# A change to a kernel

A Trainium2 kernel in raw Bass. Each change is traced through the code before it is run; then its result is given, and at the end why.

## The inputs

From the reference program:

~~~python
D_MODEL = 1024
BATCH = 1
SEQ = 256
DEPTH = 2
CHUNK = 64
N_MIXERS = 2
RMS_EPS = 1e-6
SWA_WINDOW = 128
SWA_CHUNKS = SWA_WINDOW // CHUNK
A_HEADS = 16
A_KV_HEADS = 4
A_GROUP = A_HEADS // A_KV_HEADS
A_HEAD_DIM = 64
A_Q_DIM = A_HEADS * A_HEAD_DIM
A_KV_DIM = A_KV_HEADS * A_HEAD_DIM
A_QKV_DIM = A_Q_DIM + 2 * A_KV_DIM
B_QK_HEADS = 8
B_V_HEADS = 16
B_HEAD_DIM = 128
B_QK_DIM = B_QK_HEADS * B_HEAD_DIM
B_V_DIM = B_V_HEADS * B_HEAD_DIM
B_CONV_DIM = 2 * B_QK_DIM + B_V_DIM
B_IN_DIM = B_CONV_DIM + B_V_DIM + 2 * B_V_HEADS
CONV_WIDTH = 4
D_FF_DENSE = 2816
N_EXPERTS = 8
TOP_K = 2
D_FF_EXPERT = 3584
kernel_name = 'hybrid_swa_sink_gdn_moe_trunk'
_drawn_inputs = setup_inputs
def setup_inputs(seed: int = 0) -> dict:
    key = jax.random.key(seed)
    ks = jax.random.split(key, 24)
    n_a = (DEPTH + 1) // 2
    n_b = DEPTH // 2
    f32 = jnp.float32
    def w(k, shape, fan_in):
        return jax.random.normal(k, shape, f32) * (fan_in ** -0.5)
    dt = jnp.exp(jax.random.uniform(ks[9], (n_b, B_V_HEADS), f32, np.log(1e-3), np.log(1e-1)))
    return {
        'x': jax.random.normal(ks[0], (BATCH, SEQ, D_MODEL), f32),
        'norm_g': 1.0 + 0.02 * jax.random.normal(ks[1], (DEPTH, 2, D_MODEL), f32),
        'final_norm_g': 1.0 + 0.02 * jax.random.normal(ks[2], (D_MODEL,), f32),
        'attn_w_qkv': w(ks[3], (n_a, D_MODEL, A_QKV_DIM), D_MODEL),
        'attn_b_qkv': 0.02 * jax.random.normal(ks[4], (n_a, A_QKV_DIM), f32),
        'attn_sinks': 0.5 * jax.random.normal(ks[5], (n_a, A_HEADS), f32),
        'attn_w_o': w(ks[6], (n_a, A_Q_DIM, D_MODEL), A_Q_DIM),
        'dn_w_in': w(ks[7], (n_b, D_MODEL, B_IN_DIM), D_MODEL),
        'dn_conv_w': w(ks[8], (n_b, CONV_WIDTH, B_CONV_DIM), CONV_WIDTH),
        'dn_a_log': jnp.log(jax.random.uniform(ks[10], (n_b, B_V_HEADS), f32, 1.0, 16.0)),
        'dn_dt_bias': dt + jnp.log(-jnp.expm1(-dt)),
        'dn_norm_g': 1.0 + 0.02 * jax.random.normal(ks[11], (n_b, B_HEAD_DIM), f32),
        'dn_w_o': w(ks[12], (n_b, B_V_DIM, D_MODEL), B_V_DIM),
        'ffn_w_gate': w(ks[13], (n_a, D_MODEL, D_FF_DENSE), D_MODEL),
        'ffn_w_up': w(ks[14], (n_a, D_MODEL, D_FF_DENSE), D_MODEL),
        'ffn_w_down': w(ks[15], (n_a, D_FF_DENSE, D_MODEL), D_FF_DENSE),
        'moe_w_router': w(ks[16], (n_b, D_MODEL, N_EXPERTS), D_MODEL),
        'moe_w_gate': w(ks[17], (n_b, N_EXPERTS, D_MODEL, D_FF_EXPERT), D_MODEL),
        'moe_w_up': w(ks[18], (n_b, N_EXPERTS, D_MODEL, D_FF_EXPERT), D_MODEL),
        'moe_w_down': w(ks[19], (n_b, N_EXPERTS, D_FF_EXPERT, D_MODEL), D_FF_EXPERT),
    }
def setup_inputs(seed=0):
    import zlib
    import numpy as np
    out = dict(_drawn_inputs(seed))
    spreads = {}
    factors = {}
    for name, (base, spread) in spreads.items():
        noise = np.random.default_rng([zlib.crc32(name.encode()), seed]).standard_normal(out[name].shape)
        drawn = base * np.exp(spread * noise) if base else spread * noise
        out[name] = jnp.asarray(drawn.astype(out[name].dtype))
    for name, factor in factors.items():
        out[name] = (out[name] * factor).astype(out[name].dtype)
    return out
~~~

## The kernel

This version passes the check below. Parts that the changes do not touch are left out, as marked.

~~~python
from contextlib import ExitStack
import numpy as np
import concourse.bass as bass
from concourse import mybir
ALU = mybir.AluOpType
ACT = mybir.ActivationFunctionType
F32 = mybir.dt.float32
F32R = mybir.dt.float32r
I32 = mybir.dt.int32
U32 = mybir.dt.uint32
AX_X = mybir.AxisListType.X
P = 128
SEQ = 256
TB = SEQ // P
D = 1024
KT = D // P
# ... lines 17 to 32 left out
TILE, TILES = 32, 3
SLOTS = TILE * TILES
PASSES = -(-SEQ // SLOTS)
# ... lines 36 to 41 left out
def table():
    i, j = np.arange(P)[:, None], np.arange(P)[None, :]
    parts = {
        "ident": i == j,
        "tri": i <= j,
        "ones": (i >= 0) & (j >= 0),
        "iota": np.where(j < SLOTS, j, 1000) + 0 * i,
# ... lines 49 to 52 left out
    parts["iota32"] = j % TILE + 0 * i
    parts["dump"] = np.where(j < TILES, 4 * (2 * SEQ + TILE * j + i % TILE), 0) + i // TILE
    at, out = 0, []
# ... lines 56 to 60 left out
def alibi():
# ... lines 62 to 64 left out
    first = a.copy()
    first[:, :, :CHUNK] = -BIG
    return np.ascontiguousarray(np.stack([first, a]).astype(np.float32).reshape(2, P, PAIRS * P))
def trunk(nc, x, norm_g, final_norm_g, w_qkv, b_qkv, sinks, w_o, w_in, conv_w, a_log, dt_bias, dn_norm_g,
          dn_w_o, f_gate, f_up, f_down, w_router, e_gate, e_up, e_down, tab, ali, out):
    sems = {}
    psum = nc.alloc_psum_tensor("banks", [P, 8 * 512], F32)
    bank = [psum[:, n * 512:(n + 1) * 512] for n in range(8)]
    products = psum[:, 0:TILES * 512].rearrange("p (t c) -> p t c", t=TILES)
    base = (nc.sbuf_base + 63) // 64 * 64
    KB = 1024
    def at(name, n, kb, dt=F32, parts=P):
        return nc.alloc_sbuf_tensor_at(name, [parts, n], dt, offset=base + int(kb * KB))
# ... lines 78 to 83 left out
    X = at("X", TB * D, 112)[:, :].rearrange("p (b d) -> p b d", b=TB)
    tabs = at("tabs", 10 * P, 120)
    par = at("par", 964, 128)
    S = at("S", GH * BH, 131.875)[:, :].rearrange("p (h d) -> p h d", h=GH)
    W0 = 133.875
    squares = at("squares", TB * D, W0 + 4)[:, :].rearrange("p (b d) -> p b d", b=TB)
# ... lines 90 to 119 left out
    Ac = [at(f"Ac{n}", 8 * 64, W0 + kb)[:, :].rearrange("p (n f) -> p n f", n=8) for n, kb in enumerate((52, 54))]
    Ec = at("Ec", 8 * 64, W0 + 10)[:, :].rearrange("p (n f) -> p n f", n=8)
    Tc = at("Tc", GH * P, W0 + 8)[:, :].rearrange("p (h f) -> p h f", h=GH)
    Pc = at("Pc", GH * 64, W0 + 68)[:, :].rearrange("p (h f) -> p h f", h=GH)
# ... lines 124 to 134 stand in the diff
    scatter_rows = at("scatter_rows", TILES, W0 + 30.3125, I32)
    dest = at("dest", TB * TURNS, W0 + 30.5)[:, :].rearrange("p (b e) -> p b e", b=TB)
    tilerow = at("tilerow", TB * TURNS * 2 * TILES, W0 + 30.75)[:, :].rearrange("p (b e t) -> p b e t", b=TB, t=2 * TILES)
    over1, over2, pos32 = (at(n_, TB * (TURNS + 1), W0 + kb)[:, :].rearrange("p (b e) -> p b e", b=TB)
                           for n_, kb in (("over1", 32), ("over2", 32.25), ("pos32", 32.5)))
    h2_rows = nc.dram_tensor("h2_rows", [SEQ, D], F32).ap()
    y_rows = nc.dram_tensor("y_rows", [2 * SEQ + P, D], F32).ap()
    xg_rows = at("xg", KT * SLOTS, W0 + 22)
    xg = xg_rows[:, :].rearrange("p (t k s) -> p t k s", t=TILES, k=KT)
    ylast = at("ylast", TILES * 256, W0 + 26)
    yrow = at("yrow", TILES * 256, W0 + 33)
    zeros = at("zeros", D, W0 + 0)
    chosen = at("chosen", 2 * TB * D, W0 + 0)[:, :].rearrange("p (k b d) -> p k b d", k=2, b=TB)
    esil = at("esil", TILES * 512, W0 + 36)[:, :].rearrange("p (t c) -> p t c", t=TILES)
    ehid = at("ehid", TILES * 256, W0 + 57)
    ehT = [at(f"ehT{n}", TILES * 256, W0 + 60 + 3 * n) for n in range(2)]
    selr = at("selr", TB * TILES * P, W0 + 54)[:, :].rearrange("p (b t s) -> p b t s", b=TB, t=TILES)
    selTr = at("selTr", TB * TILES * P, W0 + 66)
    late = at("late", 2 * P, W0 + 70)
    iota32, dump = late[:, 0:P], late[:, P:P + 2 * TILES]
    hTf = at("hTf", KT * SEQ, W0 + 34)[:, :].rearrange("p (k t) -> p k t", k=KT)
    gain3 = at("gain3", D, W0 + 42)
    H3 = at("H3", TB * D, W0 + 46)[:, :].rearrange("p (b d) -> p b d", b=TB)
# ... lines 158 to 166 left out
    gcol = small(4 * KT)
# ... lines 168 to 172 left out
    wr = small(KT * NE)
# ... lines 174 to 183 left out
    own, earlier = ranks[:, 0:3 * NE], ranks[:, 3 * NE:6 * NE]
    wba = at("wba", KT * 2 * VH, W0 + 72.0 - 1)
# ... lines 186 to 188 left out
    grow = at("grow", P, 132.875, parts=4 * KT)
    def tb_(name):
        return tabs[:, TABLE[name]:TABLE[name] + P]
    ident = tb_("ident")
    with ExitStack() as ctx:
        def sem(name):
            if name not in sems:
                sems[name] = ctx.enter_context(nc.semaphore(name))
            return sems[name]
# ... lines 198 to 208 left out
        def rows(w, k0):
# ... lines 210 to 214 left out
        for c in range(4):
            rows(w_o, c * 256)
        P_FFN = len(panels)
        FCH = DFF // 256
        for c in range(FCH + 1):
# ... lines 220 to 222 left out
            if c:
                rows(f_down, (c - 1) * 256)
# ... lines 225 to 257 left out
        def expert_landed(n, done):
            r = n - P_MOE
            return landed[r % RING], done * (16 * EP // RING) + (dense_landed[r % RING] + 16 * (r // RING + 1))
# ... lines 261 to 299 left out
        def _(sp):
            x_rows = x[0].rearrange("(b p) d -> p b d", p=P)
            sp.dma_start(ident, tab[:, 0:P]).then_inc(ident_loaded, 16)
            sp.dma_start(X[:, :, 0:D // 2], x_rows[:, :, 0:D // 2]).then_inc(x_loaded, 16)
            sp.dma_start(grow[:, :], norm_g.rearrange("l n (k p) -> (l n k) p", p=P)).then_inc(sem("rows_loaded"), 16)
            sp.dma_start(cwrow[:, :], conv_w[0].rearrange("w (t c) -> (w t) c", c=P)).then_inc(sem("rows_loaded"), 16)
            sp.dma_start(X[:, :, D // 2:], x_rows[:, :, D // 2:]).then_inc(x_late, 16)
# ... lines 307 to 329 left out
            sp.dma_start(wr.rearrange("p (k e) -> p k e", k=KT), w_router[0].rearrange("(k p) e -> p k e", p=P)).then_inc(loads, 16)
# ... lines 331 to 387 left out
            sp.wait_ge(sem("h2_ready"), TB)
            sp.dma_start(gain3[:, :], final_norm_g.rearrange("(a d) -> a d", a=1).partition_broadcast(P)[:, 0]).then_inc(gain_loaded, 16)
            for b in range(TB):
                sp.wait_ge(sem("h_ready"), b + 1)
                sp.dma_start(out[0, b * P:(b + 1) * P, :], H3[:, b, :]).then_inc(sem("out_stored"), 16)
            sp.wait_ge(sem("out_stored"), 16 * TB)
        @block.gpsimd
        def _(pool):
# ... lines 396 to 468 left out
            pool.wait_ge(sem("h2_ready"), TB)
            pool.dma_start(h2_rows.rearrange("(b p) d -> p b d", p=P), H3).then_inc(sem("rows_gathered"), 16)
# ... lines 471 to 499 left out
        def _(act):
# ... lines 501 to 505 left out
            def hi(n, v):
# ... lines 507 to 509 left out
                if v == 0:
                    act.copy(whi[:, PANEL // 2:PANEL], raw[:, PANEL // 2:PANEL]).then_inc(hi_ready, 1)
                    return
                act.copy(slot(whi, n, SPLIT), slot(raw, n, RAW)).then_inc(hi_ready, 1)
# ... lines 514 to 530 left out
            act.copy(whi[:, 0:PANEL // 2], raw[:, 0:PANEL // 2]).then_inc(sem("first_half_hi"), 1)
# ... lines 532 to 537 left out
            act.copy(vsh[HD:P, 0, :], qkv[0:HD, 0, QKV - 256:])
            act.copy(vsh[0:HD, 1, :], qkv[HD:P, 0, QKV - 256:])
            act.copy(vsh[HD:P, 1, :], qkv[0:HD, 1, QKV - 256:]).then_inc(sem("vsh_ready"), 1)
            hi_panels.upto(4)
            def heads_sb(f0, f1, step):
                for f in range(f0, f1, step):
                    act.wait_ge(sem("head_psum"), f + 1)
                    act.copy(head_dst(f), head_src(f)).then_inc(sem("head_sb"), 1)
# ... lines 546 to 558 left out
            def probs_T(n):
# ... lines 560 to 562 left out
                for h in range(2):
                    i = act.copy(pT[:, 4 * h:4 * h + 4, :], bank[h].rearrange("p (j c) -> p j c", j=4))
                i.then_inc(sem("pT_ready"), 1)
            def attended_hi(n):
                act.wait_ge(sem("oT_psum"), n + 1)
                o_ = bank[2 + n % 2].rearrange("p (j t) -> p j t", j=PAIRS)
                act.copy(xhi[:, :].rearrange("p (j t) -> p j t", j=PAIRS)[:, :, n * CHUNK:(n + 1) * CHUNK], o_)\
# ... lines 570 to 587 left out
            for c in range(FCH + 1):
                if c < FCH:
# ... lines 590 to 597 left out
                    act.copy(hhi[:, :], bank[2]).then_inc(sem("hhi_ready"), 1)
# ... lines 599 to 601 left out
            act.copy(hhi[:, 0:256], wba[:, :]).then_inc(sem("wba_hi"), 1)
# ... lines 603 to 605 left out
            act.copy(hid[0:2 * VH, 0:SEQ], bank[4][0:2 * VH, 0:SEQ]).then_inc(sem("baT_ready"), 1)
# ... lines 607 to 616 left out
            def gate_sums():
                act.wait_ge(sem("gates_psum"), 3)
                act.activation(egc, bank[5][:, 0:32], ACT.Exp)
                act.copy(gc, bank[5][:, 0:32]).then_inc(sem("gate_act"), 1)
# ... lines 621 to 629 left out
            def outputs_hi(g):
                for f in range(2):
                    act.wait_ge(sem("on_psum"), 2 * g + f + 1)
                    act.copy(onhi[:, f * 512:(f + 1) * 512], bank[f]).then_inc(sem("onhi_ready"), 1)
# ... lines 634 to 640 left out
            for g in range(GROUPS):
# ... lines 642 to 661 left out
                for b in range(TB):
                    i = act.copy(qk[:, 4 * b:4 * b + 4, :], four(4 + b))
# ... lines 664 to 672 left out
                for b in range(TB):
                    i = act.copy(qkT[:, 4 * b:4 * b + 4, :], four(b))
                i.then_inc(sem("qkT_ready"), 1)
                act.wait_ge(sem("qdT_psum"), g + 1)
                for b in range(TB):
                    i = act.copy(qdecT[:, 4 * b:4 * b + 4, :], four(4 + b))
                i.then_inc(sem("qdT_ready"), 1)
                ahead(2)
                for lv in range(1, LEVELS):
                    u = g * (LEVELS - 1) + lv - 1
                    if lv < LEVELS - 1:
                        for q in range(2):
                            act.wait_ge(*((sem("TT_ready"), 4 * (u - 1) + 2 * q + 2) if lv > 1 else (sem("TT0_ready"), 2 * g + 2)))
                            for b in range(TB):
                                n_ = slice(4 * b + 2 * q, 4 * b + 2 * q + 2)
                                i = act.copy(of_blocks(Ec[:, n_, :], lv, None), of_blocks(TT[:, n_, :], lv, 0))
                            i.then_inc(sem("Ec_ready"), 1)
                    for q in range(2):
                        act.wait_ge(sem("T_psum"), 2 * u + q + 1)
                        act.copy(Tc[:, 2 * q:2 * q + 2, :], bank[q][:, 0:256].rearrange("p (h f) -> p h f", h=2))\
# ... lines 693 to 697 left out
                for b in range(TB):
                    i = act.copy(wT[:, 4 * b:4 * b + 4, :], four(4 + b))
                i.then_inc(sem("wT_ready"), 1)
                for b in range(TB):
                    act.wait_ge(sem("v_psum"), g * TB + b + 1)
                    act.copy(vnew, bank[2].rearrange("p (h d) -> p h d", h=GH)).then_inc(sem("v_ready"), 1)
# ... lines 704 to 709 left out
                        ahead(9)
            outputs_hi(GROUPS - 1)
            hi_panels.upto(P_MOE - 1)
# ... lines 713 to 735 stand in the diff
                act.copy(dst[:, 512:768], bank[5][:, 0:256]).then_inc(sem(name), 1)
            def body(it, last):
                def used(i):
# ... lines 739 to 741 left out
                if last:
                    act.wait_ge(sem("selT_psum"), 1)
                    act.copy(selTr[:, 0:512], bank[6])
                    act.copy(selTr[:, 512:768], bank[7][:, 0:256]).then_inc(sem("selT_ready"), 1)
                silu(used(G2 + 8), True)
                silu(used(G3 + 4), False)
                if last:
                    return
# ... lines 750 to 757 stand in the diff
            with act.Fori(0, final) as it:
                body(it, False)
            body(final, True)
# ... lines 761 to 764 left out
        def _(dve):
# ... lines 766 to 770 left out
            def lo(n, v):
                if v == 0:
                    h_ = slice(0, PANEL // 2)
                    dve.wait_ge(sem("first_half_hi"), 1)
                    dve.tensor_tensor(wlo[:, h_], raw[:, h_], whi[:, h_].bitcast(F32), ALU.subtract)\
                        .then_inc(sem("first_half_lo"), 1)
                    h_ = slice(PANEL // 2, PANEL)
                    dve.wait_ge(hi_ready, 1)
                    dve.tensor_tensor(wlo[:, h_], raw[:, h_], whi[:, h_].bitcast(F32), ALU.subtract).then_inc(lo_ready, 1)
                    return
                dve.wait_ge(hi_ready, v + 1)
                dve.tensor_tensor(slot(wlo, n, SPLIT), slot(raw, n, RAW), slot(whi, n, SPLIT).bitcast(F32),
                                  ALU.subtract).then_inc(lo_ready, 1)
            lo_panels = Split(lo)
            def split_lo(norm):
                for j in range(4):
                    dve.wait_ge(sem("xhi_ready"), 4 * norm + j + 1)
                    for k in range(2 * j, 2 * j + 2):
                        s_ = slice(k * SEQ, (k + 1) * SEQ)
                        i = dve.scalar_tensor_tensor(out=xlo[:, s_], in0=bank[j][:, k % 2 * SEQ:(k % 2 + 1) * SEQ],
                                                     scalar=gcol[:, norm * KT + k:norm * KT + k + 1],
                                                     in1=xhi[:, s_].bitcast(F32), op0=ALU.mult, op1=ALU.subtract)
# ... lines 793 to 805 left out
            dve.tensor_copy(convw, bank[4][:, 4 * KT:4 * KT + P])
            dve.tensor_copy(gcol, bank[4][:, 0:4 * KT]).then_inc(sem("gcol_ready"), 1)
            dve.wait_ge(sem("gcol_ready"), 1)
            split_lo(0)
            for c in range(3):
# ... lines 811 to 814 left out
                for b in range(TB):
                    s_ = slice(QKV_COLS[c], QKV_COLS[c] + 512)
# ... lines 817 to 827 left out
            def largest(n):
# ... lines 829 to 838 left out
                dve.tensor_tensor(es[n], sink8, mx[n], ALU.subtract).then_inc(sem("max_ready"), 1)
# ... lines 840 to 851 left out
            def attended_lo(n):
# ... lines 853 to 855 left out
                dve.tensor_tensor(x3, bank[2 + n % 2].rearrange("p (j t) -> p j t", j=PAIRS), h3, ALU.subtract)\
# ... lines 857 to 874 left out
            for c in range(FCH + 1):
                if c < FCH:
# ... lines 877 to 879 left out
                    for b in range(TB):
                        s_ = slice(b * 256, b * 256 + 256)
# ... lines 882 to 886 left out
                    dve.tensor_tensor(hlo[:, :], bank[2], hhi[:, :].bitcast(F32), ALU.subtract)\
# ... lines 888 to 892 left out
            dve.tensor_tensor(hlo[:, 0:256], wba[:, :], hhi[:, 0:256].bitcast(F32), ALU.subtract).then_inc(sem("wba_lo"), 1)
# ... lines 894 to 916 left out
            dve.tensor_tensor(etail, bank[5][:, 32:64], gc, ALU.subtract).then_inc(sem("gate_dve"), 1)
# ... lines 918 to 921 left out
            w3 = wr.rearrange("p (k e) -> p k e", k=KT)
            dve.tensor_tensor(w3, w3, gcol[:, 3 * KT:4 * KT].unsqueeze(2).broadcast_to([P, KT, NE]), ALU.mult)
# ... lines 924 to 930 left out
            def outputs_lo(g):
                for f in range(2):
                    dve.wait_ge(sem("onhi_ready"), 2 * g + f + 1)
                    s_ = slice(f * 512, (f + 1) * 512)
                    dve.tensor_tensor(onlo[:, s_], bank[f], onhi[:, s_].bitcast(F32), ALU.subtract).then_inc(sem("onlo_ready"), 1)
# ... lines 936 to 954 left out
            for g in range(GROUPS):
# ... lines 956 to 966 left out
                for b in range(TB):
                    col = gc[:, b * VH + g * GH:b * VH + g * GH + GH].unsqueeze(2).broadcast_to([P, GH, P])
                    i = dve.tensor_tensor(E[:, 4 * b:4 * b + 4, :], bank[b].rearrange("p (n f) -> p n f", n=4), col, ALU.subtract)
# ... lines 970 to 998 left out
                eye = ident.unsqueeze(1).broadcast_to([P, GH, P])
# ... lines 1000 to 1007 left out
                for b in range(TB):
                    dve.wait_ge(sem("TT0_psum"), 2 * g + b + 1)
                    dve.tensor_tensor(TT[:, 4 * b:4 * b + 4, :], eye, bank[b].rearrange("p (n f) -> p n f", n=4), ALU.subtract)\
                        .then_inc(sem("TT0_ready"), 1)
                ahead(2)
                for lv in range(1, LEVELS):
# ... lines 1014 to 1025 left out
                    for q in range(2):
                        dve.wait_ge(sem("dTT_psum"), 2 * u + q + 1)
                        for b in range(TB):
                            d_ = of_blocks(bank[2 + 2 * b + q][:, 0:128].rearrange("p (h f) -> p h f", h=2), lv, None)
                            t_ = of_blocks(TT[:, 4 * b + 2 * q:4 * b + 2 * q + 2, :], lv, 1)
                            dve.tensor_tensor(t_, t_, d_, ALU.subtract).then_inc(sem("TT_ready"), 1)
# ... lines 1032 to 1050 left out
            lo_panels.upto(P_MOE - 1)
            for h in range(2):
                add_outputs(GROUPS - 1, h, lambda b, h: 4 + 2 * b + h).then_inc(sem("x_ready"), 1)
            dve.wait_ge(sem("x_ready"), 6)
            for b in range(TB):
                i = dve.tensor_tensor_reduce(H3[:, b, :], X[:, b, :], X[:, b, :], 1.0, 0.0, ALU.mult, ALU.add, ms[:, b:b + 1])
            i.then_inc(sem("ms_ready"), 1)
            for h in range(2):
                i = dve.memset(bank[4 + h], 0.0)
            i.then_inc(sem("zeroed"), 1)
            dve.wait_ge(gain_loaded, 16)
            dve.wait_ge(sem("rs_ready"), 4 + 3 * GROUPS)
# ... lines 1063 to 1071 stand in the diff
                eT = ehT[0 if even else 1]
                dve.wait_ge(sem("esil_ready"), u + 1)
                if earlier_:
                    dve.wait_ge(sem("ehT_ready"), u)
                for s in range(2):
                    i = dve.tensor_tensor(ehid[64 * s:64 * s + 64, 0:TILES * n_ // 2].rearrange("p (t k j) -> p t k j", t=TILES, k=k_),
                                          by_row(products, s), by_row(esil, s), ALU.mult)
                i.then_inc(sem("ehid_ready"), 1)
                dve.wait_ge(sem("ehid_ready"), u + 1)
                dve.transpose(eT[:, 0:TILES * n_ // 2], ehid[:, 0:TILES * n_ // 2]).then_inc(sem("ehT_ready"), 1)
            def select(turn):
# ... lines 1083 to 1088 stand in the diff
                return i
            def select_last(turn):
                for b in range(TB):
                    for t in range(TILES):
                        i = dve.tensor_scalar(selr[:, b, t, :], iota32, float(TILE * t), pos[:, b, bass.ds(turn, 1)],
# ... lines 1094 to 1102 left out
            def body(it, last):
# ... lines 1104 to 1106 left out
                if not last:
                    dve.wait_ge(sem("numbers_read"), it + 1)
                    select32(it + 1).then_inc(sem("sel_ready"), 1)
                hidden(it * ECH + 2, True, True)
                if not last:
                    dve.wait_ge(sem("y_stored"), it * 48 + 112)
                    dve.tensor_copy(scatter_rows[:, :], next_rows[:, 0:TILES]).then_inc(sem("scatter_rows_ready"), 1)
                    dve.wait_ge(sem("scatter_rows_ready"), it + 2)
                    next_turn_rows(it + 1, it + 2).then_inc(sem("numbers_read"), 1)
# ... lines 1116 to 1124 stand in the diff
                hidden(it * ECH + 4, True, True)
            def next_turn_rows(turn, count):
                dve.wait_ge(sem("numbers_psum"), count)
                e_ = bank[6][:, 0:TURNS * 2 * TILES].rearrange("p (e t) -> p e t", t=2 * TILES)[:, bass.ds(turn, 1), :]
# ... lines 1129 to 1147 left out
            link(i)
            msk = own[:, 0:TB * NE]
            dve.tensor_tensor(earlier[:, NE:2 * NE], oh1[:, 0:NE], oh2[:, 0:NE], ALU.add)
            link(dve.tensor_tensor(msk, oh1, oh2, ALU.add))
# ... lines 1152 to 1165 stand in the diff
            dve.tensor_scalar(tmp8[:, 0:1], cnt, 2.0 * SLOTS + 0.5, 1.0, ALU.is_gt, ALU.mult)
            link(dve.tensor_scalar(cnt, cnt, float(SLOTS) + 0.5, 1.0, ALU.is_gt, ALU.mult))
# ... lines 1168 to 1173 stand in the diff
            link(dve.scalar_tensor_tensor(out=pos32, in0=over1, scalar=-float(TILE), in1=pos, op0=ALU.mult, op1=ALU.add))
            link(dve.scalar_tensor_tensor(out=pos32, in0=over2, scalar=-float(TILE), in1=pos32, op0=ALU.mult, op1=ALU.add))
            select32(0)
            link(dve.tensor_reduce(rowcol[:, 2:3], tb_("tri"), AX_X, ALU.add))
# ... lines 1178 to 1186 left out
            link(dve.scalar_tensor_tensor(out=dest, in0=dest, scalar=-2.0 * SEQ, in1=pos[:, :, 0:TURNS],
                                          op0=ALU.add, op1=ALU.subtract))
            lists = ((0, dest), (TILES, rowcol[:, 0:TB].unsqueeze(2).broadcast_to([P, TB, TURNS])))
            for t, rows_ in lists:
                dve.tensor_tensor(tilerow[:, :, :, t + 1], rows_, over1[:, :, 0:TURNS], ALU.mult)
                i = dve.tensor_tensor(tilerow[:, :, :, t + 2], rows_, over2[:, :, 0:TURNS], ALU.mult)
            link(i)
            for t, rows_ in lists:
                i = dve.tensor_tensor(tilerow[:, :, :, t], rows_, tilerow[:, :, :, t + 1], ALU.subtract)
            link(i)
            for t, rows_ in lists:
                i = dve.tensor_tensor(tilerow[:, :, :, t + 1], tilerow[:, :, :, t + 1], tilerow[:, :, :, t + 2], ALU.subtract)
            link(i)
            link(dve.tensor_copy(scatter_rows[:, :], dump[:, 0:TILES]))
# ... lines 1201 to 1205 left out
            for b in range(TB):
                e_ = slice(b * NE + NE - 1, b * NE + NE)
                i = dve.tensor_scalar(cmb[:, b:b + 1], oh1[:, e_], gt[:, b:b + 1], None, ALU.mult)
            link(i)
            for b in range(TB):
                e_ = slice(b * NE + NE - 1, b * NE + NE)
# ... lines 1212 to 1228 left out
            link(dve.tensor_tensor_reduce(H3[:, 1, :], X[:, 1, :], X[:, 1, :], 1.0, 0.0, ALU.mult, ALU.add, ms[:, 1:2]))
# ... lines 1230 to 1233 left out
            for b in range(TB):
                dve.scalar_tensor_tensor(out=H3[:, b, :], in0=X[:, b, :], scalar=rs[:, b:b + 1], in1=gain3[:, :],
                                         op0=ALU.mult, op1=ALU.mult).then_inc(sem("h_ready"), 1)
        @block.tensor
        def _(pe):
# ... lines 1239 to 1243 left out
            def xT(k, b):
                s_ = slice(k * SEQ + b * P, k * SEQ + (b + 1) * P)
# ... lines 1246 to 1248 left out
            def first_panel(outs):
                for k0 in (0, 2):
                    pe.wait_ge(*((lo_ready, 1) if k0 else (sem("first_half_lo"), 1)))
                    pe.wait_ge(sem("xlo_ready"), k0 // 2 + 1)
                    for b in range(TB):
                        for k in (k0, k0 + 1):
                            i = triple(outs[b], *xT(k, b), 0, slice(k * 512, (k + 1) * 512), k == 0, False)
                i.then_inc(panel_used, 1)
                return 1
            def wide_panel(n, half, outs):
# ... lines 1259 to 1261 left out
                for b in range(TB):
                    for k in range(4):
# ... lines 1264 to 1266 left out
                        i = triple(outs[b], *xT(kt, b), n, slice(k * 512, (k + 1) * 512), kt == 0, kt == KT - 1)
                i.then_inc(panel_used, 1)
                return n + 1
            def narrow_panel(n, outs, norm=None):
                use(n)
                for b in range(TB):
                    for k in range(KT):
                        if norm is not None and b == 0 and k % 2 == 0:
                            pe.wait_ge(sem("xlo_ready"), 4 * norm + k // 2 + 1)
                        i = triple(outs[b], *xT(k, b), n, slice(k * 256, (k + 1) * 256), k == 0, k == KT - 1)
                i.then_inc(panel_used, 1)
                return n + 1
            def row_half(n, b, lhs, first, last):
                use(n)
                for k in range(2):
                    for h in range(2):
                        i = triple(bank[4 + 2 * b + h], *lhs(k, b), n, slice(k * 1024 + h * 512, k * 1024 + (h + 1) * 512),
                                   first and k == 0, last and k == 1)
                return i
            def last_rows(n, lhs):
                use(n)
                for h in range(2):
                    for b in range(TB):
                        for k in range(2):
                            i = triple(bank[4 + 2 * b + h], *lhs(k, b), n, slice(k * 1024 + h * 512, k * 1024 + (h + 1) * 512),
# ... lines 1292 to 1299 left out
            def transposed(h_, norm):
                for j in range(4):
# ... lines 1302 to 1305 left out
                    for kk in range(2):
                        for b in range(TB):
                            k = 2 * j + kk
                            i = pe.transpose(bank[j][:, kk * SEQ + b * P:kk * SEQ + (b + 1) * P],
                                             h_[:, b, k * P:(k + 1) * P], ident)
                    i.then_inc(sem("hT_psum"), 1)
            def keep_clock(count, o_):
                for _ in range(count):
                    pe.matmul(o_, spare[:, 0:P], spare[:, :], start=True, stop=True)
            pe.wait_ge(sem("spare_ready"), 1)
            keep_clock(10, bank[7])
            pe.wait_ge(ident_loaded, 16)
            pe.wait_ge(sem("rows_loaded"), 32)
            pe.transpose(bank[4][:, 0:4 * KT], grow[:, :], ident[0:4 * KT, 0:4 * KT])
            pe.transpose(bank[4][:, 4 * KT:4 * KT + P], cwrow[:, :], ident).then_inc(sem("rows_psum"), 1)
            transposed(X, 0)
            keep_clock(12, bank[7])
            def heads_T(f0, f1):
                for f in range(f0, f1):
                    if f >= 4:
                        pe.wait_ge(sem("head_sb"), f - 3)
                    for m in range(2):
                        col = (HEADS + 2 * f + m) * HD if f < 2 else (2 * f - 4 + m) * HD
                        for b in range(TB):
                            i = pe.transpose(bank[f % 4][0:HD, m * SEQ + b * P:m * SEQ + (b + 1) * P],
                                             qkv[:, b, col:col + HD], ident)
# ... lines 1332 to 1484 left out
            def outputs_T(g):
                pe.wait_ge(sem("o_done"), TB * (g + 1))
                for f in range(2):
                    for kk in range(2):
                        for b in range(TB):
                            i = pe.transpose(bank[f][:, kk * SEQ + b * P:kk * SEQ + (b + 1) * P],
                                             group_part(g)[:, b, (2 * f + kk) * P:(2 * f + kk + 1) * P], ident)
                    i.then_inc(sem("on_psum"), 1)
            for i in range(12):
                if i == 4:
                    keep_clock(15, bank[0])
# ... lines 1496 to 1503 left out
            for g in range(GROUPS):
                done = [0]
                def filling(place):
                    for k in range(done[0], FILLED[g][place]):
# ... lines 1508 to 1515 left out
                    done[0] = max(done[0], FILLED[g][place])
                for half in range(2):
                    pe.wait_ge(sem(("prj_qk_ready", "prj_v_ready")[half]), g + 1)
                    for t in range(4 * half, 4 * half + 4):
                        src = (group_part(g), prj_v)[half]
                        for b in range(TB):
                            i = pe.transpose(conv_src(t)[:, b * P:(b + 1) * P], src[:, b, t % 4 * P:(t % 4 + 1) * P], ident)
                    i.then_inc(sem("ch_psum"), 1)
                filling(0)
                if g == GROUPS - 1:
                    pe.wait_ge(sem("z_scaled"), GROUPS)
                    keep_clock(5, bank[6])
# ... lines 1528 to 1530 left out
                if g == GROUPS - 1:
                    keep_clock(14, bank[6])
                pe.wait_ge(sem("convs_ready"), 2 * g + 1)
                for t in range(4):
                    for b in range(TB):
                        i = pe.transpose(bank[4 + b][:, t * P:(t + 1) * P], cvall[:, t, b * P:(b + 1) * P], ident)
# ... lines 1537 to 1545 left out
                for t in range(4):
                    for b in range(TB):
                        i = pe.transpose(bank[2 + b][:, t * P:(t + 1) * P], cvall[:, 4 + t, b * P:(b + 1) * P], ident)
# ... lines 1549 to 1552 left out
                for b in range(TB):
                    for t in range(4):
                        i = pe.transpose(bank[b][:, t * P:(t + 1) * P], qk[:, 4 * b + t, :], ident)
# ... lines 1556 to 1566 left out
                for m in range(8):
                    i = pe.transpose(bank[4 + m // 4][:, m % 4 * P:(m % 4 + 1) * P], qdec[:, m, :], ident)
                i.then_inc(sem("qdT_psum"), 1)
                filling(5)
                for b in range(TB):
                    pe.wait_ge(sem("T0_ready"), 2 * g + b + 1)
                    for h in range(GH):
                        i = pe.transpose(bank[b][:, h * P:(h + 1) * P], T[:, 4 * b + h, :], ident)
# ... lines 1575 to 1578 left out
                for lv in range(1, LEVELS):
                    u = g * (LEVELS - 1) + lv - 1
                    for q in range(2):
# ... lines 1582 to 1595 left out
                        for h in (2 * q, 2 * q + 1):
                            for b in range(TB):
                                i = pe.matmul(bank[q][64 * b:64 * b + 64, h % 2 * P:(h % 2 + 1) * P],
                                              (Ec if lv < LEVELS - 1 else TT)[:, 4 * b + h, 0:64], ident, start=True, stop=True)
                        i.then_inc(sem("T_psum"), 1)
                    filling(6 + lv)
                    for q in range(2):
                        pe.wait_ge(sem("P_ready"), 2 * u + q + 1)
                        pe.wait_ge(sem("T_ready"), 2 * u + q + 1)
                        for h in (2 * q, 2 * q + 1):
                            for b in range(TB):
                                k_ = slice(64 * b, 64 * b + 64)
# ... lines 1608 to 1639 left out
            keep_clock(14, bank[6])
            outputs_T(GROUPS - 1)
            keep_clock(4, bank[6])
# ... lines 1643 to 1647 left out
            for k in range(KT):
                if k % 2 == 0:
                    pe.wait_ge(sem("hTf_ready"), k // 2 + 1)
                for b in range(TB):
# ... lines 1652 to 1663 stand in the diff
            def gate_up(n0, done, first, end, wide_=True):
                k_, n_ = (2, 512) if wide_ else (4, 256)
                for i in range(first // 2, end // 2):
                    w = []
                    for n in (n0 + 2 * i, n0 + 2 * i + 1):
                        pe.wait_ge(*expert_landed(n, done))
                        w.append(expert_slot(n)[:, :].rearrange("p (k s h c) -> p k s h c", k=k_, s=2, h=2))
                    for k in range(k_):
                        kt = k_ * i + k
                        for t in range(TILES):
                            for q in range(4):
                                last = pe.matmul(bank[t][TILE * q:TILE * (q + 1), 0:n_].rearrange("p (s c) -> p s c", s=2),
                                                 xg[:, t, kt, :], w[q // 2][:, k, :, q % 2, :],
                                                 start=kt == 0, stop=kt == KT - 1)
                    last.then_inc(panel_used, 2)
            def down(n0, done, u, even, m0, m1, wide_, first, last):
                pe.wait_ge(sem("ehT_ready"), u + 1)
                eT = ehT[0 if even else 1]
                for m in range(m0, m1):
                    n = n0 + m
                    pe.wait_ge(*expert_landed(n, done))
                    w = expert_slot(n)
                    for k in range(2):
                        for t in range(TILES):
                            h_ = (t * (8 if wide_ else 4) + 2 * m + k) * TILE
                            for q in range(4):
                                at_ = k * 1024 + q * 256
                                i = pe.matmul(token_tile(4, t, q, 256), eT[:, h_:h_ + TILE], w[:, at_:at_ + 256],
                                              start=first and m == 0 and k == 0 and t % 2 == 0, stop=last and m == m1 - 1 and k == 1, skip_group_check=t % 2 == 1)
                    i.then_inc(panel_used, 1)
            def hidden_done(u):
                pe.wait_ge(sem("ehid_ready"), u + 1)
            def row_numbers():
                for b in range(TB):
# ... lines 1698 to 1718 stand in the diff
                pe.wait_ge(sem("yrow_ready"), it + 1)
                down(B_MOE + D0, it, it * ECH, True, 0, 3, True, True, False)
                if last:
                    pe.wait_ge(sem("selr_ready"), 1)
                    for t in range(TILES):
                        for b in range(TB):
                            k = t * TB + b
                            i = pe.transpose(bank[6 + k // 4][:, k % 4 * P:(k % 4 + 1) * P], selr[:, b, t, :], ident)
# ... lines 1727 to 1733 left out
                if not last:
                    pe.wait_ge(sem("sel_ready"), it + 2)
# ... lines 1736 to 1741 left out
                down(B_MOE + D2, it, it * ECH + 2, True, 0, 4, True, False, False)
                if not last:
                    pe.wait_ge(sem("xg_ready"), it * 2 + 4)
                hidden_done(it * ECH + 3)
                if not last:
# ... lines 1747 to 1756 stand in the diff
            row_numbers()
            gate_up(P_MOE, 0, 4, 8)
            pe.wait_ge(sem("numbers_read"), 1)
# ... lines 1760 to 1767 left out
            for b in range(TB):
                for q in range(4):
                    p_ = slice(TILE * q, TILE * (q + 1))
                    for t in range(TILES):
                        i = pe.matmul(bank[LAST_BANKS[4 * b + q]][:, 0:256], selTr[p_, (t * TB + b) * P:(t * TB + b + 1) * P],
                                      ylast[p_, t * 256:(t + 1) * 256], start=t == 0, stop=t == TILES - 1)
# ... lines 1774 to 1779 left out
def kernel(**inputs):
# ... lines 1781 to 1792 left out
    args.append(nc.dram_tensor("out_0_dram", (1, SEQ, D), F32, kind="ExternalOutput").ap())
# ... lines 1794 to 1796 left out
~~~

## The check

Each version is built for the chip and then run in the instruction-level simulator with its race detector on. The run must end, and the outputs must be finite and agree with the reference within bounds. A version can fail by a data race, a semaphore race, a deadlock, NaN or inf, wrong values, a read of memory that it has not written, or a refusal by the build. The simulator fills memory that was never written with NaN and refuses most reads of bytes that still belong to an earlier tile. The race detector takes semaphore waits and drains, with what follows from them, as order. Queue order serves between TensorE's matmuls and transposes, except in the row-tile case below; on another engine it does not order a compute instruction's write after an earlier compute instruction's read, whatever the distance. It also counts as data races, when nothing orders them, two engines on one PSUM bank and 32-partition quadrant, reads included; two matmuls from different row tiles of one tiling mode into one bank and quadrant; and two Pool instructions in which different Q7 cores both read or both write the same 16 partitions, the cores being counted from each operand's start partition. A wait on an engine's compute instruction covers its earlier compute instructions. Most reads of SBUF or PSUM bytes last written under another tensor's name are refused, padding included.

## Change 1, to the kernel above

~~~diff
--- before.py
+++ after.py
@@ -124,11 +124,10 @@
     vnew = at("vnew", GH * BH, W0 + 0)[:, :].rearrange("p (h d) -> p h d", h=GH)
     osq = at("osq", 512, W0 + 8)
     otmp = [at(f"otmp{b}", 512, W0 + kb) for b, kb in enumerate((10, 2))]
-    h2hi = at("h2hi", TB * D, W0 + 0, F32R)[:, :].rearrange("p (b d) -> p b d", b=TB)
-    h2lo = at("h2lo", TB * D, W0 + 8, F32R)[:, :].rearrange("p (b d) -> p b d", b=TB)
-    sel = at("sel", TB * P, W0 + 20, F32R)[:, :].rearrange("p (b s) -> p b s", b=TB)
+    first_picked = psum[:, 512:512 + TILES * 256]
+    sel = at("sel", TB * P, W0 + 20)[:, :].rearrange("p (b s) -> p b s", b=TB)
     sel32 = at("sel32", TB * P, W0 + 21)[:, :].rearrange("p (b s) -> p b s", b=TB)
-    picked = at("picked", D, W0 + 16)
+    picked = at("picked", TILES * 256, W0 + 16)
     rowcol = at("rowcol", 4, W0 + 30.125)
     next_rows = at("next_rows", 2 * TILES, W0 + 30.25, I32)
     gather_rows = next_rows[:, TILES:2 * TILES]
@@ -713,23 +712,10 @@
             for j in range(4):
                 act.wait_ge(sem("hT_psum"), 13 + j)
                 act.copy(hTf[:, 2 * j:2 * j + 2, :], bank[j].rearrange("p (k t) -> p k t", k=2)).then_inc(sem("hTf_ready"), 1)
-            for b in range(TB):
-                act.wait_ge(sem("h2_ready"), b + 1)
-                act.copy(h2hi[:, b, :], H3[:, b, :]).then_inc(sem("h2hi_ready"), 1)
             def silu(used, wide_):
                 n_ = 512 if wide_ else 256
                 act.wait_ge(panel_used, used)
                 act.activation(esil[64:P, :, 0:n_], products[0:64, :, 0:n_], ACT.Silu).then_inc(sem("esil_ready"), 1)
-            def picked_rows(done):
-                for h in range(2):
-                    act.wait_ge(sem("pick_psum"), done + (h + 1))
-                    act.copy(picked[:, h * 512:(h + 1) * 512], bank[6 + h]).then_inc(sem("picked_ready"), 1)
-            def gathered_sb():
-                for h in range(2):
-                    act.wait_ge(sem("gath_psum"), h + 1)
-                    rows_ = bank[6 + h].rearrange("p (k s) -> p k s", k=4)[:, :, 0:SLOTS]
-                    act.copy(xg[:, :, 4 * h:4 * h + 4, :].rearrange("p t k i -> p k t i"),
-                             rows_.rearrange("p k (t i) -> p k t i", t=TILES)).then_inc(sem("xg_ready"), 1)
             def output_row(used, dst, name):
                 act.wait_ge(panel_used, used)
                 act.copy(dst[:, 0:512], bank[4])
@@ -750,8 +736,6 @@
                 silu(used(GN + 8), True)
             act.wait_ge(sem("route_dve"), 1)
             act.activation(e2[:, 0:2], e2[:, 0:2], ACT.Exp).then_inc(sem("route_act"), 1)
-            picked_rows(0)
-            gathered_sb()
             silu(P_MOE + 8, True)
             act.wait_ge(sem("npass_ready"), 1)
             final = last_turn(act)
@@ -1063,9 +1047,6 @@
             for b in range(TB):
                 dve.scalar_tensor_tensor(out=H3[:, b, :], in0=X[:, b, :], scalar=rs[:, b:b + 1], in1=gain3[:, :],
                                          op0=ALU.mult, op1=ALU.mult).then_inc(sem("h2_ready"), 1)
-            def h2_low(b):
-                dve.wait_ge(sem("h2hi_ready"), b + 1)
-                dve.tensor_tensor(h2lo[:, b, :], H3[:, b, :], h2hi[:, b, :].bitcast(F32), ALU.subtract).then_inc(sem("h2lo_ready"), 1)
             def hidden(u, even, wide_, earlier_=True):
                 k_, n_ = (8, 512) if wide_ else (4, 256)
                 by_row = lambda t, s: t[64:P, :, s * n_ // 2:(s + 1) * n_ // 2].rearrange("p t (j k) -> p t k j", k=k_)
@@ -1083,6 +1064,10 @@
                 for b in range(TB):
                     i = dve.tensor_scalar(sel[:, b, :], tb_("iota"), pos[:, b, bass.ds(turn, 1)], None, ALU.is_equal)
                 return i
+            def tokens_T(rows):
+                for t in range(TILES):
+                    i = dve.transpose(xg[:, t, :, :], rows[:, t * 256:(t + 1) * 256].rearrange("p (j k) -> p k j", k=KT))
+                i.then_inc(sem("xg_ready"), 2)
             def select32(turn):
                 for b in range(TB):
                     i = dve.tensor_scalar(sel32[:, b, :], iota32, pos32[:, b, bass.ds(turn, 1)], None, ALU.is_equal)
@@ -1116,9 +1101,7 @@
                 hidden(it * ECH + 3, False, False)
                 if not last:
                     dve.wait_ge(sem("rows_gathered"), it * 16 * TILES + 16 * TILES + 16)
-                    for t in range(TILES):
-                        i = dve.transpose(xg[:, t, :, :], picked[:, t * 256:(t + 1) * 256].rearrange("p (j k) -> p k j", k=KT))
-                    i.then_inc(sem("xg_ready"), 2)
+                    tokens_T(picked)
                 if last:
                     add_chosen()
                     return
@@ -1152,14 +1135,12 @@
             dve.tensor_tensor(earlier[:, 2 * NE:], own[:, 0:NE], own[:, NE:2 * NE], ALU.add).then_inc(sem("masks_ready"), 1)
             link(dve.tensor_tensor(e2[:, 0:2], t3[:, :, 1], t3[:, :, 0], ALU.subtract))
             dve.tensor_tensor(e2[:, 0:2], e2[:, 0:2], rs, ALU.mult).then_inc(sem("route_dve"), 1)
-            h2_low(0)
             dve.wait_ge(sem("gates_psum"), 5)
             by_block = lambda t: t.rearrange("p (b e) -> p b e", b=TB)
             dve.tensor_reduce(cnt, bank[0][:, 2 * NE:3 * NE], AX_X, ALU.max)
             link(dve.tensor_tensor(pos[:, :, 0:NE], by_block(bank[0][:, 0:TB * NE]), by_block(msk), ALU.mult))
             link(dve.tensor_scalar(pos[:, :, 0:NE], pos[:, :, 0:NE], -1.0, None, ALU.add))
             select(0).then_inc(sem("sel_ready"), 1)
-            h2_low(1)
             for p in range(1, PASSES):
                 dve.tensor_scalar(pos[:, :, p * NE:(p + 1) * NE], pos[:, :, 0:NE], -float(p * SLOTS), None, ALU.add)
             dve.tensor_scalar(pos[:, :, TURNS:], pos[:, :, 0:1], -float(PASSES * SLOTS), None, ALU.add)
@@ -1168,6 +1149,8 @@
             link(dve.tensor_tensor(cnt, cnt, tmp8[:, 0:1], ALU.add))
             link(dve.tensor_copy(npass[:, :], cnt))
             dve.tensor_copy(cnt, cnt).then_inc(sem("npass_ready"), 1)
+            dve.wait_ge(sem("pick_psum"), 1)
+            tokens_T(first_picked)
             dve.wait_ge(sem("late_loaded"), 16)
             dve.tensor_scalar(over1, pos, TILE - 0.5, 1.0, ALU.is_gt, ALU.mult)
             link(dve.tensor_scalar(over2, pos, 2 * TILE - 0.5, 1.0, ALU.is_gt, ALU.mult))
@@ -1652,12 +1635,11 @@
                     i = pe.matmul(bank[6 + b][:, 0:NE], hTf[:, k, b * P:(b + 1) * P], wr[:, k * NE:(k + 1) * NE],
                                   start=k == 0, stop=k == KT - 1)
             i.then_inc(sem("gates_psum"), 1)
-            keep_clock(13, bank[1])
+            keep_clock(6, bank[5])
             pe.wait_ge(sem("masks_ready"), 1)
             pe.matmul(bank[0][:, 0:3 * NE], tb_("tri"), own, start=True, stop=False)
             pe.matmul(bank[0][:, 0:3 * NE], tb_("ones"), earlier, start=False, stop=True).then_inc(sem("gates_psum"), 1)
-            keep_clock(8, bank[1])
-            pe.wait_ge(sem("h2lo_ready"), TB)
+            keep_clock(4, bank[5])
             def token_tile(first, t, q, width):
                 at_ = t * width
                 return bank[first + at_ // 512][TILE * q:TILE * (q + 1), at_ % 512:at_ % 512 + width]
@@ -1698,21 +1680,15 @@
                     i = pe.matmul(bank[6][:, 0:TURNS * 2 * TILES], sel32[:, b, :], tilerow[:, b, :, :].rearrange("p e t -> p (e t)"),
                                   start=b == 0, stop=b == TB - 1)
                 i.then_inc(sem("numbers_psum"), 1)
-            def pick(tokens):
-                pe.wait_ge(sem("sel_ready"), tokens + 1)
-                for h in range(2):
-                    s_ = slice(h * 512, (h + 1) * 512)
-                    for b in range(TB):
-                        pe.matmul(bank[6 + h], sel[:, b, :], h2hi[:, b, s_], start=b == 0, stop=False)
-                        i = pe.matmul(bank[6 + h], sel[:, b, :], h2lo[:, b, s_], start=False, stop=b == TB - 1)
-                    i.then_inc(sem("pick_psum"), 1)
-            def gather():
-                by_block = picked[:, :].rearrange("p (r k) -> p k r", k=KT)
-                for h in range(2):
-                    pe.wait_ge(sem("picked_ready"), 2)
-                    for k in range(4):
-                        i = pe.transpose(bank[6 + h][:, k * P:(k + 1) * P], by_block[:, 4 * h + k], ident)
-                    i.then_inc(sem("gath_psum"), 1)
+            def pick():
+                pe.wait_ge(sem("h2_ready"), TB)
+                pe.wait_ge(sem("sel_ready"), 1)
+                for b in range(TB):
+                    for t in range(TILES):
+                        for q in range(4):
+                            i = pe.matmul(token_tile(1, t, q, 256), sel[:, b, TILE * t:TILE * (t + 1)], H3[:, b, q * 256:(q + 1) * 256],
+                                          start=b == 0 and t % 2 == 0, stop=b == TB - 1, skip_group_check=t % 2 == 1)
+                i.then_inc(sem("pick_psum"), 1)
             def body(it, last):
                 hidden_done(it * ECH)
                 gate_up(B_MOE + G1, it, 0, 8)
@@ -1747,10 +1723,8 @@
                     gate_up(B_MOE + GN, it, 0, 8)
                 down(B_MOE + (D3_LAST if last else D3), it, it * ECH + 3, False, 0, 2, False, False, True)
             pe.wait_ge(sem("zeroed"), 1)
-            pick(0)
-            keep_clock(4, bank[1])
-            gather()
-            keep_clock(6, bank[1])
+            pick()
+            keep_clock(5, bank[5])
             pe.wait_ge(sem("xg_ready"), 2)
             gate_up(P_MOE, 0, 0, 4)
             pe.wait_ge(sem("scatter_rows_ready"), 1)
~~~

### Trace

1. The hunks, in order.
- Allocations: `h2hi` and `h2lo` go. `sel` becomes F32. `picked` shrinks to 768 columns. `first_picked` names `psum[:, 512:1280]`.
- ACT definitions: the `h2hi` copies, `picked_rows` and `gathered_sb` go, with `h2hi_ready`, `picked_ready` and the `xg_ready` increments by ACT.
- ACT calls: `picked_rows(0)` and `gathered_sb()` go.
- DVE: `h2_low` and its two calls go. `tokens_T(rows)` is factored out and also called once after `npass_ready`, behind `pick_psum >= 1`.
- PE: three `keep_clock` targets move from bank 1 to bank 5 (a fourth call is dropped). The `h2lo_ready` wait goes. `pick` is rewritten into banks 1 and 2, and `gather` goes.

2. Shape of the new pick. `token_tile(1, t, q, 256)` has `at_ = 256t`. For t=0 it is bank 1 columns 0:256, for t=1 bank 1 columns 256:512, for t=2 bank 2 columns 0:256, on partitions 32q to 32q+31. `first_picked` covers columns 512:512+768, which is bank 1 whole and bank 2 0:256. Slice `t*256:(t+1)*256` therefore meets tile t. All four quadrants are written, so no column of `first_picked` is unwritten.

3. Do the accumulation flags hold when t=0 and t=1 share a bank? `start=b == 0 and t % 2 == 0`. At b=0, t=0, q=0..3 each start clears bank 1 on quadrant q and writes columns 0:256. At t=1 there is no start; the bits of columns 256:512 are clear, so the product overwrites. At t=2 a start clears bank 2 per quadrant. At b=1 nothing starts and all 12 pieces complete by accumulation. The Trainium skill's PSUM page allows this idiom: `first_mm` only on the first matmul in a bank and quadrant, later groups on disjoint columns. `skip_group_check=t % 2 == 1` marks the piece with no start of its own, as in `down`.

4. Are the operands legal? `sel[:, b, 32t:32t+32]` and `H3[:, b, q*256:...]` are both F32 SBUF on 128 partitions. The output has 32 partitions starting at 32q, so the column tile matches, and 256 columns fit one bank. All pieces use the full rows, so no two row tiles meet.

5. Is the layout the one the experts expect? The removed path put feature `8r + k` at partition r, block k, through `"p (r k) -> p k r"`. The new transpose takes token i on partition 32q+i, local column 8j+k, and a 32x32 block transpose puts it on partition 32q+j, block k, column i. The feature is 256q + 8j + k = 8(32q+j) + k. The mapping agrees, for t=0, 1 and 2, with slot 32t+i from the columns of `sel`. `xg` is fully written: 3 tiles, 8 blocks, 32 columns.

6. Is the DVE transpose from PSUM allowed? Each instruction has one PSUM input, fp32, inside one bank, and writes SBUF. The PSUM page lets VectorE read any aligned dtype there. On transpose itself the skill's VectorE page names only the SBUF destination, which is met.

7. Who used banks 1 and 2 before `pick`? ACT reads `bank[j]` for `hTf`, j=0..3, incrementing `hTf_ready`. The router loop has PE wait `hTf_ready >= k // 2 + 1`, up to 4 at k=6, before `pick`. So the ACT reads are finished. Old warming matmuls in bank 1 are gone. DVE reads bank 0 for `cnt` and `pos`; `pick` does not touch bank 0.

8. After `pick`: DVE waits `pick_psum >= 1`, incremented once on the last of 24 matmuls, and matmuls complete in program order. `gate_up(P_MOE, 0, 0, 4)` rewrites banks 0 to 2 only after `pe.wait_ge(sem("xg_ready"), 2)`. The increment of 2 sits on the third transpose; the wait covers DVE's earlier reads, bank 0 included.

9. Could the new `keep_clock(..., bank[5])` race with `dve.memset(bank[4 + h], 0.0)`? The memsets stand before the two H3 writes that raise `h2_ready`. PE reaches `keep_clock(6, bank[5])` after all `hTf_ready` waits, and hTf comes from transposes of H3. The line with the wait before those transposes is left out, but they read H3, which DVE wrote after the memset, and that part passes already. The order follows through DVE, PE and ACT. The DVE reads of `add_outputs` are earlier still.

10. The zero in bank 5 is then overwritten: does a value leak? `down` in turn 0 begins with `start` on t=2, bank 5, so nothing is added to it. The first `output_row` copies bank 5 0:256 into `yrow`, but `scatter_rows` first holds `dump[:, 0:TILES]`, rows 2·SEQ and above. The content is finite, being products of `spare`, and written. ACT's read waits `panel_used`, raised by PE after the warming, and `down` waits `yrow_ready`. No output is touched.

11. Semaphore counts. `xg_ready`: DVE adds 2 before the loop, then 2 per turn; at it=0 the wait is 4 and at it=1 it is 6, matching `it * 2 + 4`. `sel_ready`: `select(0)` gives 1 for `pick`, and `select32(it + 1)` gives it+2. `h2_ready` reaches TB=2.

12. Is there a cycle? DVE waits `pick_psum` after it has raised `zeroed`, `h2_ready`, `masks_ready`, `sel_ready` and `npass_ready`. Before `pick`, PE needs of DVE nothing raised later than those. ACT goes from `route_act` to `silu(P_MOE + 8)`, and needs PE's panels, which need `xg_ready`. The chain runs forward.

13. Reused bytes. `xg` at W0+22 is 3 KiB, now written by DVE instead of ACT. `pick` waits for `sel_ready`, a DVE instruction, and for `hTf_ready`, an ACT one, so `pick_psum` covers older DVE, ACT and PE use there. `sel32` ends at W0+22 and touches nothing. H3 at W0+46..54 is not rewritten until the closing norm; `esil` ends at W0+42. `picked` is now first written by the gather DMA under its own name, and `tokens_T(picked)` waits `rows_gathered` 64 at it=0 for 16 plus three gathers; the Pool lines are left out, and the waits for that DMA are unchanged.

14. Does a line still wait on a removed increment? None printed names `h2hi_ready`, `h2lo_ready`, `picked_ready` or `gath_psum`. `pick_psum` now ends at 1 rather than 2, and the only printed waiter asks 1. Who fills `zeros` at W0+0, once under `h2hi`, is left out, so that wait cannot be examined.

15. Weighing. fp32 one-hot products reproduce H3 at least as well as the hi/lo split. The riskiest access is the DVE read of banks 1 and 2 ahead of the expert matmuls, closed by `pe.wait_ge(sem("xg_ready"), 2)`. The remaining doubt is an unseen wait on a removed count. The forecast is a pass.

Verdict before the run: it passes the check (chance of passing: 82 in 100).

### Result

The version failed with a data race.

~~~text
PsumBankConflict: PSUM bank conflict (core 0): PE WRITE(banks) and the earlier DVE WRITE(banks) both use PSUM bank 5, partitions 0-31, and nothing orders them: the earlier instruction is DVE instruction #574 and engine PE is only synchronized with DVE instructions through #568.
Prior Instruction I-3041 : DVE Memset out=[dt.float32@banks_set+2560:[[4096, 128], [1, 512]]] mode=Const constant=0  update:S[zeroed]++1
Current Instruction I-7743 :  PE Matmult out=[dt.float32@banks_set+2560:[[4096, 128], [1, 512]]] in=[dt.float32r@spare_146_set:[[512, 128], [1, 512]], dt.float32r@spare_146_set:[[512, 128], [1, 128]]] start_tensor_calc=True stop_tensor_calc=True tile_size=(128, 128) tile_position=(0, 0) 
~~~

## Trying a fix

PE's 512-column matmul from `spare` writes bank 5 while the DVE Memset #574, which raises `zeroed`, is unordered with it. PE is synchronized with DVE only through #568. This is `keep_clock(6, bank[5])` behind the router loop, which the change moved off bank 1. Step 9 puts it after the memset through H3, but `w3` carries the gain and `e2` is multiplied by `rs`, so the router transposes likely read X, gated by `x_ready`. After that increment DVE still issues two reductions and both memsets. The `hTf_ready` waits add nothing later from DVE. A repair can order the write after the memset or use another bank. Bank 1 is idle there: its ACT copy is covered by `hTf_ready`, and `pick` comes later. The second warming call follows `masks_ready`, the third `zeroed`, both later than the memset.

~~~diff
--- before.py
+++ after.py
@@ -1636,5 +1636,5 @@
                                   start=k == 0, stop=k == KT - 1)
             i.then_inc(sem("gates_psum"), 1)
-            keep_clock(6, bank[5])
+            keep_clock(6, bank[1])
             pe.wait_ge(sem("masks_ready"), 1)
             pe.matmul(bank[0][:, 0:3 * NE], tb_("tri"), own, start=True, stop=False)
~~~

The first warming goes back to the bank it used in the passing version, after ACT's copies out of it. Later `pick` clears bank 1 per quadrant with its starts, so no warming product or bit survives into the picked tokens. The other two calls stay on bank 5 behind waits that cover the memset. What remains is a fault hidden by this one: a left-out wait on a removed count, or the new DVE read and write of `xg`. Chance of passing: 85 in 100.

The patched version passed the check.

The run confirms that the reported write was the first warming call's; it was a simulator run, not one on a chip. The patch cures the fault with no added wait. It gives up the move of that one call to bank 5; moving `pe.wait_ge(sem("zeroed"), 1)` above the call would have kept it, untried. That the router transposes read X is a guess at left-out lines, marked likely. No other printed place needs mending.

## Why change 1 failed

The rule is the checker's and, for a chip, that of the Trainium skill's PSUM page: two engines on one bank and 32-partition quadrant need an order between them. Before the change no warming call here shared a bank with the memsets.

On a chip, overlap in time would raise `PSUM_COLLISION` and status 1004 by the PSUM page. Whether the two overlap depends on timing, not run.

The trace in hindsight. Step 9 went wrong. It asked the right question, then closed it with "hTf comes from transposes of H3" and "they read H3, which DVE wrote after the memset". The operand of those transposes was assumed.

The printed arithmetic could have tested that assumption. With an `H3` already scaled by `rs` and `gain3`, the gain folded into `w3` and the scaling of `e2` by `rs` would both be applied twice. So `hTf` implies no wait on `h2_ready`.

Step 15 therefore named the wrong access as riskiest. Step 10 called the overwriting of the zeros in bank 5 harmless, and the patched version, whose later warming calls still overwrite them, passes. Its view of that content was not what failed.

To carry over. When warming matmuls move to another PSUM bank, list every other engine's accesses to the new bank's quadrants, before and after the matmuls, and find the wait, direct or through another engine, that orders each of them against the matmuls; establish from the arithmetic which tensor feeds an intermediate before using it as the ordering chain.
